# A change to a kernel

A Trainium2 kernel in raw Bass. Each change is traced through the code before it is run; then its result is given, and at the end why.

## The inputs

From the reference program:

~~~python
D_MODEL = 1024
BATCH = 1
SEQ = 256
DEPTH = 2
DEC_BATCH = 1
DEC_SEQ = 64
PAST_LEN = 512
CHUNK = 64
Q_BLOCK = 128
RET_HEADS = 4
RET_DK = D_MODEL // 16
RET_DV = 2 * RET_DK
DIFF_HEADS = 4
DIFF_DH = D_MODEL // 16
DIFF_DV = 2 * DIFF_DH
D_FF = ((8 * D_MODEL // 3 + 255) // 256) * 256
ROPE_THETA = 10000.0
EPS = 1e-6
N_SUB = 3
RET_QK_W = RET_HEADS * RET_DK
RET_V_W = RET_HEADS * RET_DV
DIFF_QK_W = DIFF_HEADS * 2 * DIFF_DH
DIFF_V_W = DIFF_HEADS * DIFF_DV
IN_SIZES = (RET_QK_W, RET_QK_W, RET_V_W, RET_V_W, DIFF_QK_W, DIFF_QK_W, DIFF_V_W)
D_IN = sum(IN_SIZES)
MIX_W = RET_V_W + DIFF_V_W
kernel_name = "hybrid_retention_diffattn_streaming_step"
_drawn_inputs = setup_inputs
def setup_inputs(seed: int = 0) -> dict:
    key = jax.random.key(seed)
    ks = jax.random.split(key, 20)
    f32 = jnp.float32
    nrm = lambda k, shp, s: jax.random.normal(k, shp, f32) * s
    return {
        "x_prompt": nrm(ks[0], (BATCH, SEQ, D_MODEL), 1.0),
        "x_sample": nrm(ks[1], (DEC_BATCH, DEC_SEQ, D_MODEL), 1.0),
        "cache_k": nrm(ks[2], (DEPTH, DEC_BATCH, PAST_LEN, DIFF_HEADS, 2, DIFF_DH), 1.0),
        "cache_v": nrm(ks[3], (DEPTH, DEC_BATCH, PAST_LEN, DIFF_HEADS, DIFF_DV), 1.0),
        "state_ret": nrm(ks[4], (DEPTH, DEC_BATCH, RET_HEADS, RET_DK, RET_DV), 0.5),
        "c_prompt": nrm(ks[5], (BATCH, D_MODEL), 1.0),
        "c_sample": nrm(ks[6], (DEC_BATCH, D_MODEL), 1.0),
        "w_ada": nrm(ks[7], (DEPTH, D_MODEL, N_SUB * 3 * D_MODEL), 0.5 * D_MODEL ** -0.5),
        "b_ada": nrm(ks[8], (DEPTH, N_SUB * 3 * D_MODEL), 0.01),
        "g_norm": 1.0 + nrm(ks[9], (DEPTH, N_SUB, D_MODEL), 0.01),
        "w_ff_up": nrm(ks[10], (DEPTH, 2, D_MODEL, 2 * D_FF), D_MODEL ** -0.5),
        "w_ff_down": nrm(ks[11], (DEPTH, 2, D_FF, D_MODEL), D_FF ** -0.5),
        "w_in": nrm(ks[12], (DEPTH, D_MODEL, D_IN), D_MODEL ** -0.5),
        "w_out": nrm(ks[13], (DEPTH, MIX_W, D_MODEL), MIX_W ** -0.5),
        "g_qk": 1.0 + nrm(ks[14], (DEPTH, 2, DIFF_DH), 0.01),
        "w_lambda": nrm(ks[15], (DEPTH, 4, DIFF_DH), 0.1),
        "g_sub": 1.0 + nrm(ks[16], (DEPTH, DIFF_DV), 0.01),
    }
def setup_inputs(seed=0):
    import zlib
    import numpy as np
    out = dict(_drawn_inputs(seed))
    spreads = {}
    factors = {'g_norm': 4.153, 'g_qk': 5.415, 'w_lambda': 8.0, 'g_sub': 23.549, 'cache_k': 8.0}
    for name, (base, spread) in spreads.items():
        noise = np.random.default_rng([zlib.crc32(name.encode()), seed]).standard_normal(out[name].shape)
        drawn = base * np.exp(spread * noise) if base else spread * noise
        out[name] = __import__('jax').numpy.asarray(drawn.astype(out[name].dtype))
    for name, factor in factors.items():
        out[name] = (out[name] * factor).astype(out[name].dtype)
    return out
~~~

## The kernel

This version passes the check below. Parts that the changes do not touch are left out, as marked.

~~~python
from contextlib import ExitStack
import concourse.bass as bass
from concourse import mybir
import numpy as np
F32 = mybir.dt.float32
F32R = mybir.dt.float32r
ALU = mybir.AluOpType
ACT = mybir.ActivationFunctionType
AX = mybir.AxisListType
P = 128
EPS = 1e-6
CHUNK = 64
# ... lines 13 to 19 left out
KB = D // P
D_FF = 2816
FB = D_FF // P
HEADS = 4
DH = 64
DV = 128
ROWS = [P, P, DEC]
COLS = [512, 512, 256]
TILE0 = [0, P, SEQ]
GROUPS = [(0, SEQ), (SEQ, TOK)]
UP, DOWN, IN, OUT = FB, KB, 12, 4
S_UP1, S_DOWN1, S_IN, S_OUT = 0, UP, UP + DOWN, UP + DOWN + IN
S_UP2 = S_OUT + OUT
S_DOWN2 = S_UP2 + UP
STEPS = S_DOWN2 + DOWN
W_STD = 8 * P
W_DOWN = FB // 2 * P
# ... lines 37 to 57 stand in the diff
        pairs = range(4 * g, 4 * g + 4)
        if is_summed(g):
            continue
        if g in PAIR_STEPS:
            out += [b for b in pairs if PAIR_STEPS[g][(b - 4 * g) // 2] == i]
        elif i == UP + DOWN:
            out += list(pairs)
    return out
def done_at(l, f, i):
    at = SUM_STEPS.index(i) if i in SUM_STEPS else len(SUM_STEPS)
    return [b // 4 for b in pairs_at(l, f, i) if b % 4 == 3 and i < UP + DOWN] + list(SUMMED[l, f][at:at + 1])
# ... lines 69 to 85 stand in the diff
    kind, b0, b1 = PARTS[q]
    return slice(b0 % 4, b0 % 4 + b1 - b0), slice(P * (b0 // 4), P * (b0 // 4) + P)
LOADS = [n for l in range(DEPTH) for f in range(2) for i in range(2, UP + DOWN + 1) for n in loads_at(l, f, i)]
SUM_LOADS = [n for n in LOADS if is_summed(n // 8)]
RQK, RV, RG, DQ, DK, DVAL = range(6)
IN_ORDER = [DK, DQ, DVAL, RQK, RV, RG]
TURN_AT = [12, 13, 14, 16, 17, 18, 19, 21, 24, 27, 38, 39, 42]
SCORES_AT = [22, 26, 30, 34, 38]
PROBS_AT = [27, 31, 35, 40, 44]
TURN_OWN_AT = [36, 40]
WEIGH_AT = [29, 33, 37, 42, 45]
RET_AT = [43, 46]
OWN_AT = 34
K_TILES, Q_TILES = (0, 1, 2), (1, 2, 0)
TURNS = len(TURN_AT)
# ... lines 101 to 104 left out
T_DC, T_DS, T_RC, T_RS = 136, 328, 520, 904
T_RET, T_QDEC, T_KDEC, T_CDEC = 1288, 2312, 2440, 2452
T_ALL = 2456
NEG = -1e30
def shape_tables():
# ... lines 110 to 117 left out
    for tile in range(3):
        pos = (np.arange(P) % DEC + PAST if tile == 2 else np.arange(P) + tile * P).astype(np.float32)
        a = (pos[:, None] * rope_freq[None, :]).astype(np.float64)
        t[:, T_DC + 64 * tile:T_DC + 64 * tile + 64] = np.concatenate([np.cos(a), np.cos(a)], 1)
# ... lines 122 to 125 left out
        for part, f in enumerate((1.0, DH ** -0.5)):
            o = 128 * tile + 64 * part
# ... lines 128 to 149 left out
def encoder(nc, x_prompt, x_sample, cache_k, cache_v, state_ret, c_prompt, c_sample, w_ada, b_ada, g_norm,
            w_ff_up, w_ff_down, w_in, w_out, g_qk, w_lambda, g_sub, tables, layer_consts,
# ... lines 152 to 166 left out
    with ExitStack() as ctx:
# ... lines 168 to 176 left out
        h_at = (nc.sbuf_base + 31) // 32 * 32
        h_hi = sb("h_hi", [P, KB, TOKS], F32R)
        h_lo = sb("h_lo", [P, KB, TOKS], F32R)
        tab = sb("tab", [P, T_ALL])
        ident = tab[:, T_ID:T_ID + P]
        ones = sb("ones", [P, P])
        pick = sb("pick", [P, 2, 2])
        silu_c = sb("silu_c", [P, 16])
# ... lines 185 to 204 left out
        g_hi = nc.alloc_sbuf_tensor_at("g_hi", [P, FB, TOK], F32R, offset=at)
        g_lo = nc.alloc_sbuf_tensor_at("g_lo", [P, FB, TOK], F32R, offset=at + FB * TOK * 4)
        after_g = at + 2 * FB * TOK * 4
        ada_raw = [nc.alloc_sbuf_tensor_at(f"ada_raw{s}", [P, 1024], F32, offset=after_g + 4096 * s) for s in range(RING)]
        at_rows = after_g + 4096 * RING
        ada_rows = nc.alloc_sbuf_tensor_at("ada_rows", [P, 256], F32, offset=at_rows)
        c_rows = nc.alloc_sbuf_tensor_at("c_rows", [16, P], F32, offset=at_rows)
        acc_end = nc.alloc_sbuf_tensor_at("acc_end", [P, 2, 1024], F32, offset=at_rows + 1024)
        lam_rows = nc.alloc_sbuf_tensor_at("lam_rows", [P, 256], F32, offset=at_rows + 1024)
        lam_prod = nc.alloc_sbuf_tensor_at("lam_prod", [P, 2, 64], F32, offset=at_rows + 2048)
        gqk_rows = nc.alloc_sbuf_tensor_at("gqk_rows", [P, 2, 64], F32, offset=at_rows + 2560)
        gsub_rows = nc.alloc_sbuf_tensor_at("gsub_rows", [P, P], F32, offset=at_rows + 3072)
        h_sample = nc.alloc_sbuf_tensor_at("h_sample", [P, KB, DEC], F32, offset=at_rows + 3584)
        first_raw = [nc.alloc_sbuf_tensor_at(f"first_raw{s}", [P, 1024], F32, offset=at + 12288 + 4096 * s)
                     for s in range(8 * FIRST_GROUPS - RING)]
        param_rows = nc.alloc_sbuf_tensor_at("param_rows", [72 + 24, DEPTH, P], F32, offset=at + 12288 + 4096 * 10)
        arena_size = (nc.sbuf_usable_end - at) // 32 * 8
        arena = early = nc.alloc_sbuf_tensor_at("arena", [P, arena_size], F32, offset=at)
# ... lines 223 to 229 left out
        y_nat = nc.alloc_sbuf_tensor_at("y_nat", [P, 3, D], F32, offset=h_at)
# ... lines 231 to 235 left out
        mix_hi_b = nc.alloc_sbuf_tensor_at("mix_hi_b", [P, KB, TOK], F32R, offset=mix_at)
        mix_lo_b = nc.alloc_sbuf_tensor_at("mix_lo_b", [P, KB, TOK], F32R, offset=mix_at + KB * TOK * 4)
        cache_t = region(4, PAST)
        probs_at = used[0]
        scratch = region(4, 512)
        region(1, 2 * 2 * (PAST + DEC) - 2048)
        nat_b = region(2, 512)
        att_at = used[0]
        nat_a, cos_buf = region(2, 512), region(2, 512)
        att = arena[:, att_at:att_at + 1792].rearrange("p (a b) -> p a b", a=1)
        rqk_raw = arena[:, att_at:att_at + 1536].rearrange("p (a b) -> p a b", a=3)
        state_out = rqk_nat.rearrange("p a b -> p (a b)")[:, 0:512].rearrange("p (a b) -> p a b", a=2)
        def tail(k, name, shape, o=0):
            return nc.alloc_sbuf_tensor_at(name, shape, F32, offset=w_at + k * FB * P * 4 + 2 * W_STD * 4 + o)
        cache_val = [tail(t, f"cache_val{t}", [P, PAST]) for t in range(4)]
# ... lines 251 to 256 stand in the diff
        ps = ctx.enter_context(nc.psum_tensor("ps", [P, 8, 512], F32))
        raw_landed = [sem(f"raw_landed{s}") for s in range(2)]
        hi_ready = sem("hi_ready")
        lo_ready = sem("lo_ready")
        step_done = sem("step_done")
        banks_free = sem("banks_free")
        ada_landed = [sem(f"ada_landed{s}") for s in range(RING)]
        ada_used = sem("ada_used")
        unit_summed, pick_ready = sem("unit_summed"), sem("pick_ready")
        acc_cleared = sem("acc_cleared")
        part_landed = [[sem(f"part_landed{q}_{n}") for n in range(4)] for q in range(len(PARTS))]
        part_used, part_copied, part_turned = sem("part_used"), sem("part_copied"), sem("part_turned")
        part_shift = sem("part_shift")
        rows_copied = sem("rows_copied")
        mod_turned = sem("mod_turned")
        mod_taken = sem("mod_taken")
        const_landed, tab_landed = sem("const_landed"), sem("tab_landed")
# ... lines 274 to 321 left out
        diff_sq, diff_out = sem("diff_sq"), sem("diff_out")
        ret_scored, ret_decayed = sem("ret_scored"), sem("ret_decayed")
        ret_done, ret_sq, ret_out = sem("ret_done"), sem("ret_sq"), sem("ret_out")
        state_done, state_copied = sem("state_done"), sem("state_copied")
        mix_turned, mix_hi, mix_lo = sem("mix_turned"), sem("mix_hi"), sem("mix_lo")
        y_turned, y_copied, y_middle = sem("y_turned"), sem("y_copied"), sem("y_middle")
        block = ctx.enter_context(nc.Block())
        def wait_apart(eng, which, value):
            eng.wait_ge(which, value)
            eng.sem_inc(passed, 1)
        def ada_slot(n):
            if n < RING or n >= 8 * FIRST_GROUPS:
                return ada_raw[(LOADS.index(n) if n >= RING else n) % RING]
            return first_raw[n - RING]
# ... lines 336 to 342 stand in the diff
                return raw_tails[:, :, 0:512]
            o = 256 * (2 * part + g)
            return w_tails[:, :, o:o + 256]
        def half_cols(s):
            s %= STEPS
            return W_DOWN if S_DOWN1 <= s < S_IN or s >= S_DOWN2 else W_STD
        def mod_col(g, sub, kind, kb):
            m = (sub * 3 + kind) * KB
            return mod[:, g, bass.ds(m + kb, 1)] if not isinstance(kb, int) else mod[:, g, m + kb:m + kb + 1]
        def block_of(a, i):
            return a[:, i, :] if isinstance(i, int) else a[:, bass.ds(i, 1), :].rearrange("p a b -> p (a b)")
        def halves(blocks):
            return blocks[:, :, SEQ:TOK].rearrange("p (a b) r -> p b a r", a=2)
        def mix_blocks(m):
# ... lines 357 to 394 left out
        def _(sp):
            for dst, src in ((tab[:, 0:T_DC], tables[:, 0:T_DC]), (c_rows[0:8, :], c_prompt.rearrange("b (k p) -> (b k) p", p=P)),
                             (c_rows[8:16, :], c_sample.rearrange("b (k p) -> (b k) p", p=P))):
                sp.dma_start(dst, src).then_inc(const_landed, 16)
            for t in range(3):
                src = x_prompt[0, t * P:(t + 1) * P, :] if t < 2 else x_sample[0]
                sp.dma_start(x_nat[0:ROWS[t], t, :], src).then_inc(x_landed, 16)
            def load(l, s, j, parts):
                nn = l * (STEPS // 2) + s // 2 + j
                wait_apart(sp, lo_ready, 4 * nn + 2 * (s % 2) + 2)
                for hf, (dst, src) in enumerate(parts):
                    if S_IN + 2 <= s < S_OUT + 2:
                        wait_apart(sp, sample_done, 2 * (l * IN + s - 2 - S_IN) + hf + 1)
                    sp.dma_start(raw[s % 2][:, dst[0]:dst[1]].rearrange("p (k c) -> p k c", k=dst[2]), src)\
# ... lines 409 to 418 left out
            def load_unit(n):
                if n >= 8 * FIRST_GROUPS:
                    place = LOADS.index(n)
                    before = LOADS[place - RING] if place >= RING else place
                    if is_summed(before // 8):
                        sp.wait_ge(unit_summed, SUM_LOADS.index(before) + 1)
                    else:
                        sp.wait_ge(ada_used, before + 1)
                layer, kind = ADA_GROUPS[n // 8]
                sp.dma_start(ada_slot(n)[:], ada_d[layer, :, n % 8, kind * D:(kind + 1) * D]).then_inc(ada_land(n)[0], 16)
            def load_params(l):
                wait_apart(sp, param_used, l + 1)
                if l > 0:
                    wait_apart(sp, ada_used, 8 * SUMMED[l - 1, 1][-1] + 8)
                for dst, src in (
                        (lam_rows[:], w_lambda[l].rearrange("a b -> (a b)").partition_broadcast(P)),
                        (gqk_rows[:], g_qk[l].rearrange("a b -> (a b)").partition_broadcast(P)),
# ... lines 436 to 443 stand in the diff
                        load_up(l, f, s0 + i, i, 0)
                    else:
                        if i == UP and len(SUMMED[l, f]) > 1:
                            wait_apart(sp, ada_used, 8 * SUMMED[l, f][1] + 8)
                        load_down(l, f, s0 + i, i - UP, 0)
                    for n in loads_at(l, f, i):
                        load_unit(n)
                    if f == 0 and i == PARAMS_AT - 1:
                        load_params(l)
                for v in range(2):
                    if f == 0:
                        load_in(l, v)
                    elif l < DEPTH - 1:
                        load(l, STEPS + v, 0, up_parts(DEPTH - 1, 0, v))
# ... lines 458 to 462 left out
            def load_part(q):
                kind, b0, b1 = PARTS[q]
                for n in range(8):
                    sp.dma_start(ada_slot(8 * (1 - kind) + n)[:, b0 * P:b1 * P],
                                 ada_d[0, :, n, kind * D + b0 * P:kind * D + b1 * P]).then_inc(part_landed[q][n // 2], 16)
                    if q == 0 and n == 1:
                        for l in range(DEPTH):
                            sp.dma_start(param_rows[0:72, l, :], b_ada[l].rearrange("(r p) -> r p", p=P))\
                                .then_inc(bias_landed, 16)
                            sp.dma_start(param_rows[72:96, l, :], g_norm[l].rearrange("s (k p) -> (s k) p", p=P))\
# ... lines 473 to 479 left out
            for l in range(DEPTH):
                load_ffn(l, 0, S_UP1)
                for n in loads_at(l, 0, UP + DOWN):
# ... lines 483 to 485 left out
                wait_apart(sp, mod_turned, FFN_GROUPS[l, 0][-1] + 1)
                sp.wait_ge(step_done, l * STEPS + S_IN + 2)
                sp.dma_start(scratch, ck_d[l]).then_inc(cache_landed, 16)
                for i in range(4, IN):
                    load_in(l, i)
                    if i == 5:
                        for t in range(4):
                            sp.dma_start(cache_val[t][:], cv_d[l][:, t, :]).then_inc(values_landed, 16)
                        sp.dma_start(state_in[:], st_d[l]).then_inc(state_landed, 16)
# ... lines 495 to 501 left out
            for half in range(2):
                cols = slice(512 * half, 512 * half + 512)
                for t in range(3) if half == 0 else (0, 1, 2):
                    if half and t == 1:
                        sp.wait_ge(y_middle, 1)
                    else:
                        sp.wait_ge(y_copied, 3 * half + t + 1 - (half and t == 2))
                    dst = y_prompt[0, t * P:(t + 1) * P, cols] if t < 2 else y_sample[0][:, cols]
                    sp.dma_start(dst, y_nat[0:ROWS[t], t, cols]).then_inc(y_landed, 16)
        @block.tensor
        def _(pe):
# ... lines 513 to 544 left out
            groups_c = silu_c[:].rearrange("p (g k) -> p g k", g=2)
            def ada_pair(b):
                group = b // 4
                if b % 4 == 0 and group >= 2:
                    wait_apart(pe, rows_copied, group - 1)
                for n in (2 * b, 2 * b + 1):
                    k = n % 8
                    pe.wait_ge(*ada_land(n))
                    for j in range(4):
                        mm = pe.matmul(ps[32 * j:32 * j + 2, 4 + group % 2, 0:256], groups_c[:, :, k],
                                       ada_slot(n)[:, 256 * j:256 * j + 256], start=(k == 0), stop=(k == 7))
                    mm.then_inc(ada_used, 1)
            def ada_sums(l, f, part):
                group = SUMMED[l, f][part]
                wait_apart(pe, rows_copied, group - 1)
                if l == 0 and f == 0:
# ... lines 561 to 567 stand in the diff
                        mm = pe.matmul(ps[32 * j:32 * j + 2, 4 + group % 2, 0:256], pick[:, g, :], acc[:, a, o:o + 256],
                                       start=(g == 0), stop=(g == 1))
                mm.then_inc(ada_used, 8)
            def part_units(q):
                kind, b0, b1 = PARTS[q]
                strips, cols = part_blocks(q)
                for n in range(8):
                    if n % 2 == 0:
                        pe.wait_ge(part_landed[q][n // 2], 32)
                    for b in range(b0, b1):
                        mm = pe.matmul(ps[32 * (b % 4):32 * (b % 4) + 2, 5 - kind, cols], groups_c[:, :, n],
                                       ada_slot(8 * (1 - kind) + n)[:, b * P:(b + 1) * P], start=(n == 0), stop=(n == 7))
                if q < len(PARTS) - 1:
                    mm.then_inc(part_used, 1)
                else:
                    mm.then_inc(ada_used, 8 * FIRST_GROUPS)
            def part_select(q):
# ... lines 585 to 591 left out
                mm = pe.matmul(ps[:, 7, 8 * q:8 * q + 8], ada_rows[rows, (1 - kind) * P:(2 - kind) * P],
                               tab[rows, T_SEL:T_SEL + 8], start=True, stop=True)
# ... lines 594 to 638 left out
            def select(group):
                wait_apart(pe, rows_copied, group + 1)
                if group:
                    wait_apart(pe, mod_taken, group)
                for c in range(2):
                    mm = pe.matmul(ps[:, 7, 8 * c:8 * c + 8], ada_rows[:, c * P:(c + 1) * P], tab[:, T_SEL:T_SEL + 8],
                                   start=True, stop=True)
                mm.then_inc(mod_turned, 1)
# ... lines 647 to 664 left out
            def ada_between(l, f, i):
                if (l, f, i) == (DEPTH - 1, 1, UP + 6):
                    turn_y(0)
                for group in selects_at(l, f, i):
                    select(group)
                if i in SUM_STEPS[:len(SUMMED[l, f])]:
                    ada_sums(l, f, SUM_STEPS.index(i))
                for b in pairs_at(l, f, i):
# ... lines 673 to 678 left out
                    return three(ps[:, 2 * u + hf, 0:TOKS], w_hi[u][:, o:o + P], w_lo[u][:, o:o + P],
                                 h_hi[:, k, :], h_lo[:, k, :], k == 0, k == KB - 1)
                for hf in range(2):
                    if hf == 1 and between:
                        between()
                    half_ready(l, s, j, hf)
                    for k in range(KB):
                        mm = block(hf, k)
                mm.then_inc(step_done, 1)
            def first_up_step(l, s, n, sq0):
                u = s % 2
                banks(l, s, 0)
                half_ready(l, s, 0, 0)
                half_ready(l, s, 0, 1)
                pe.wait_ge(shift_ready, n // 3 * 2 + (n % 3) // 2 + 1)
# ... lines 694 to 699 stand in the diff
                        pe.matmul(out, w_hi[u][:, o:o + P], h_hi[:, k, :], start=(k == 0), stop=False)
                        pe.matmul(out, w_lo[u][:, o:o + P], h_hi[:, k, :], start=False, stop=False)
                    pe.wait_ge(hl_ready, n * KB + k + 1)
                    for hf in range(2):
                        o, out = hf * W_STD + k * P, ps[:, 2 * u + hf, 0:TOKS]
                        mm = pe.matmul(out, w_hi[u][:, o:o + P], h_lo[:, k, :], start=False, stop=(k == KB - 1))
                mm.then_inc(step_done, 1)
            def down_step(l, s, j, f, first, between=None):
                u = s % 2
                banks(l, s, j)
                for hf in range(2):
                    if hf == 1 and between:
                        between()
                    half_ready(l, s, j, hf)
                    for kk in range(FB // 2):
                        k = hf * (FB // 2) + kk
                        if first:
                            pe.wait_ge(g_ready, (l * 2 + f) * FB + k + 3)
                        mm = three(ps[:, 2 * u, 0:TOK], w_hi[u][:, k * P:(k + 1) * P], w_lo[u][:, k * P:(k + 1) * P],
                                   g_hi[:, k, :], g_lo[:, k, :], k == 0, k == FB - 1)
                mm.then_inc(step_done, 1)
            def ffn(l, f, s0):
                if (l, f) == (0, 0):
                    first_steps()
                else:
                    first_up_step(l, s0, l * 3 + 2 * f, (l * 3 + 2 * f) * KB)
                    up_step(l, s0 + 1, 0)
                for i in range(2, UP):
                    up_step(l, s0 + i, 0, lambda: ada_between(l, f, i))
# ... lines 729 to 734 stand in the diff
                    sum_squares((l * 3 + 1) * KB, 2, begin=False)
# ... lines 736 to 742 stand in the diff
                if n == 1:
                    wait_apart(pe, mod_taken, FFN_GROUPS[l, 0][-1] + 1)
                for b in range(4 if rows == P else 2):
                    mm = pe.transpose(ps[:, turn_bank(n), b * P:(b + 1) * P], src[:, b * P:(b + 1) * P], ident)
                mm.then_inc(turned, 1)
            def turn_nth(l, n):
                if n < 4:
                    pe.wait_ge(cache_landed, 16 * l + 16)
                    turn(l, n, scratch[:, n, :], P)
                elif n < 10:
                    t = K_TILES[n - 4] if n < 7 else Q_TILES[n - 7]
                    wait_apart(pe, nat_ready, l * 9 + n - 3)
                    turn(l, n, (k_nat if n < 7 else q_nat)[:, t, :], ROWS[t])
                else:
                    t = n - 10
# ... lines 758 to 972 left out
            def attention_at(l, q):
                if q == 4:
                    select(FFN_GROUPS[l, 0][-1])
# ... lines 976 to 1032 left out
        def _(act):
            act.wait_ge(c_turned, 1)
            act.wait_ge(ones_ready, 1)
            act.activation(silu_c[:], ps[:, 7, 0:16], ACT.Silu).then_inc(c_silu, 1)
# ... lines 1037 to 1054 left out
            def copy_rows(group):
                act.wait_ge(ada_used, 8 * group + 8)
                if group:
                    act.wait_ge(mod_turned, group)
                act.activation(ada_rows[:], ps[:, 4 + group % 2, 0:256], ACT.Copy).then_inc(rows_copied, 1)
# ... lines 1060 to 1092 left out
            def norm_heads(l):
# ... lines 1094 to 1096 left out
                for kb in range(KB):
# ... lines 1098 to 1102 left out
                    if kb == 1:
                        copy_rows(FFN_GROUPS[l, 0][-1])
# ... lines 1105 to 1138 left out
            def ffn(l, f, s0):
                for i in range(UP):
                    if (l, f, i) == (0, 0, 0):
                        split(l, s0 + 2, 0, (0,))
                        silu_up(l, s0, 0, f, 0)
                        split(l, s0 + 2, 0, (1,))
                    else:
                        silu_up(l, s0 + i, 0, f, i)
                        split(l, s0 + i + 2)
                    for group in done_at(l, f, i):
                        copy_rows(group)
                    g_head(l, f, i)
                if f == 0:
                    act.wait_ge(lam_sums, l + 1)
                    act.activation(lam_s[:, 2:4], lam_s[:, 0:2], ACT.Exp).then_inc(lam_exp, 1)
                ready_sqrt()
                for m in range(DOWN):
                    if m == DOWN - 1:
# ... lines 1157 to 1166 stand in the diff
                act.wait_ge(turned, l * TURNS + n + 1)
                if n < 4:
                    dst, rows = cache_t[:, :, n * P:(n + 1) * P], P
                else:
                    t = K_TILES[n - 4] if n < 7 else Q_TILES[n - 7] if n < 10 else n - 10
                    rows = ROWS[t]
                    dst = k_t if n < 7 else q_t if n < 10 else rqk_t
                    dst = dst[:, :, TILE0[t]:TILE0[t] + P] if t < 2 else halves(dst)
                out = ps[:, turn_bank(n), :].rearrange("p (b r) -> p b r", b=4) if rows == P else \
                    ps[:, turn_bank(n), 0:4 * DEC].rearrange("p (b a r) -> p b a r", b=2, a=2)
                act.activation(dst, out, ACT.Copy).then_inc(turn_copied, 1)
            for l in range(DEPTH):
                if l == 0:
                    split(0, 0, 0, (0,))
                    first_square(4)
# ... lines 1182 to 1329 left out
        def _(dve):
# ... lines 1331 to 1336 left out
            dve.memset(eps_col[:], D * EPS)
            dve.memset(ones[:], 1.0).then_inc(ones_ready, 1)
            dve.memset(pick[:], 0.0)
            dve.drain()
            for g in range(2):
                last = dve.memset(pick[:, g, g:g + 1], 1.0)
            last.then_inc(pick_ready, 1)
            dve.wait_ge(x_copied, 3)
            dve.memset(ps[:, 4:6, 0:256], 0.0).then_inc(acc_cleared, 1)
            def split(l, s, j=0, halves_of=(0, 1)):
                nn = l * (STEPS // 2) + s // 2 + j
                w = half_cols(s)
                for hf in halves_of:
                    dve.wait_ge(hi_ready, 4 * nn + 2 * (s % 2) + hf + 1)
# ... lines 1351 to 1364 stand in the diff
                else:
                    last = dve.scalar_tensor_tensor(acc, unit, c, acc, ALU.mult, ALU.add)
                if g == 1:
                    last.then_inc(unit_summed, 1)
            def take(group):
                layer, kind = ADA_GROUPS[group]
                sub, what = divmod(kind, 3)
                m = slice(kind * KB, (kind + 1) * KB)
                dve.wait_ge(mod_turned, group + 1)
                dve.tensor_tensor(mod[:, :, m].rearrange("p g (j c) -> p g c j", c=2),
                                  ps[:, 7, 0:16].rearrange("p (c g j) -> p g c j", c=2, g=2),
                                  bias_t[:, layer, m].rearrange("p (j c) -> p c j", c=2).unsqueeze(1)
                                  .to_broadcast([P, 2, 2, 4]), ALU.add).then_inc(mod_taken, 1)
                dve.drain()
                if what == 1:
                    gain = gain_t[:, layer, sub * KB:(sub + 1) * KB].unsqueeze(1).to_broadcast([P, 2, KB])
                    dve.tensor_tensor(mod[:, :, m], mod[:, :, m], gain, ALU.mult)
                    dve.drain()
                elif what == 2 and sub != 1:
                    dve.tensor_scalar(mod[:, :, m], mod[:, :, m], 0.5, None, ALU.mult)
                    dve.drain()
            def take_part(q):
# ... lines 1387 to 1394 left out
                added = dve.tensor_tensor(mod[:, :, m], ps[:, 7, 8 * q:8 * q + 8].rearrange("p (g j) -> p g j", g=2)[:, :, strips],
                                          bias_t[:, 0, m].unsqueeze(1).to_broadcast([P, 2, b1 - b0]), ALU.add)
                if last:
                    added.then_inc(mod_taken, FIRST_GROUPS)
                dve.drain()
                if kind == 1:
                    gain = gain_t[:, 0, blocks].unsqueeze(1).to_broadcast([P, 2, b1 - b0])
# ... lines 1402 to 1442 left out
            def shift_columns(n):
                m = n % 3 * 3 * KB
                shift = mod[:, :, m:m + KB].rearrange("p g k -> p k g")
                dve.tensor_copy(h_hi[:, :, TOK:TOKS], shift)
                dve.drain()
                dve.tensor_tensor(h_lo[:, :, TOK:TOKS], shift, h_hi[:, :, TOK:TOKS], ALU.subtract).then_inc(shift_ready, 1)
# ... lines 1449 to 1468 left out
                kb = m + mj if not isinstance(mj, int) else m + mj
                for g, (a, b) in enumerate(GROUPS):
                    xa = x[:, kb, a:b] if isinstance(kb, int) else \
                        x[:, bass.ds(kb, 1), a:b].rearrange("p a b -> p (a b)")
                    last = dve.scalar_tensor_tensor(xa, ps[:, bank, a:b], mod_col(g, sub, 2, kb), xa,
                                                    ALU.mult, ALU.add)
                last.then_inc(x_ready, 1)
            def down_evac(l, f, m, j=0):
                s = (S_DOWN1, S_DOWN2)[f] + m
                nn = l * (STEPS // 2) + s // 2 + j
                dve.wait_ge(step_done, 2 * nn + s % 2 + 3)
                update(l, s, j, 2 * (s % 2), 2 * f, m, 2 * j)
                dve.drain().then_inc(banks_free, 1)
            def ffn(l, f, s0):
# ... lines 1483 to 1489 stand in the diff
                        split(l, s0 + 2, 0, (1,))
# ... lines 1491 to 1521 stand in the diff
                    dve.drain()
                    dve.tensor_reduce(lam_s[:, 0:2], lam_prod[:], AX.X, ALU.add).then_inc(lam_sums, 1)
                    dve.tensor_scalar(gsub_c[:], gsub_rows[:], layer_c[:, 1:2], None, ALU.mult)
                if PARAMS_AT < i <= PARAMS_AT + 6:
                    part, t = divmod(i - PARAMS_AT - 1, 3)
                    g = gqk_rows[:, part, :]
                    dve.scalar_tensor_tensor(rope_c[:, part, t, :], tab[:, T_DC + 64 * t:T_DC + 64 * t + 64],
                                             DH ** 0.5, g, ALU.mult, ALU.mult)
                    for o in range(2):
                        dve.scalar_tensor_tensor(rope_s[:, part, t, 32 * o:32 * o + 32],
                                                 tab[:, T_DS + 64 * t + 32 * o:T_DS + 64 * t + 32 * o + 32],
                                                 DH ** 0.5, g[:, 32 - 32 * o:64 - 32 * o], ALU.mult, ALU.mult)
            def lam_last(l):
                dve.wait_ge(lam_exp, l + 1)
# ... lines 1536 to 1570 left out
            for l in range(DEPTH):
                if l == 0:
                    split(0, 0, 0, (0,))
                    scale_tail(0, 0)
                    scale_tail(0, 1)
                    split(0, 0, 0, (1,))
                    scale_tail(0, 2)
                    scale_tail(0, 3)
                    take_part(1)
                    split(0, 1)
                    take_part(2)
                    scale_tail(0, 4)
                    scale_tail(0, 5)
                    take_part(3)
                    rstd_of(0)
                    take_part(4)
                    scale_tail(0, 6)
# ... lines 1588 to 1593 stand in the diff
                def rope(i):
                    tiles, dst, part = ((K_TILES, k_nat, 1), (Q_TILES, q_nat, 0))[i // 2]
                    def sums(j):
                        c = i // 2 * 3 + j
                        dve.wait_ge(nat_sq, l * 6 + c + 1)
                        w = COLS[tiles[j]]
                        group_sums(small[:, 32 + 8 * (c % 2):32 + 8 * (c % 2) + w // DH], nat_b[:, c % 2, 0:w], w // DH, DH)
                    def scaled(j):
                        t, c = tiles[j], i // 2 * 3 + j
                        w, nb = COLS[t], COLS[t] // DH
                        sm = small[:, 32 + 8 * (c % 2):32 + 8 * (c % 2) + nb]
                        power_back(l * 12 + c + 1, sm)
                        na = nat_a[:, c % 2, 0:w].rearrange("p (n w) -> p n w", n=nb)
                        dve.tensor_tensor(na, ps[:, i // 2 * 3 + t, 0:w].rearrange("p (n w) -> p n w", n=nb),
                                          sm.unsqueeze(2).to_broadcast([P, nb, DH]), ALU.mult)
                        dve.drain()
                    def turned_by(j):
# ... lines 1611 to 1614 left out
                        rotate(d, na, rope_s[:, part, t, :].unsqueeze(1).to_broadcast([P, nb, DH]), None, False, c)
                        dve.tensor_tensor(na, na, rope_c[:, part, t, :].unsqueeze(1).to_broadcast([P, nb, DH]),
# ... lines 1617 to 1641 left out
                def rope_ret(t):
                    dve.wait_ge(rqk_copied, l * 3 + (t + 1) % 3 + 1)
                    for q in range(COLS[t] // 256):
# ... lines 1645 to 1647 left out
                        c4 = tab[:, T_RC + o:T_RC + o + 64].unsqueeze(1).to_broadcast([P, HEADS, DH])
                        s4 = tab[:, T_RS + o:T_RS + o + 64].unsqueeze(1).to_broadcast([P, HEADS, DH])
# ... lines 1650 to 1654 left out
                def decay_keys():
                    dve.drain()
                    for t in range(2):
                        kd = tab[:, T_KDEC + 4 * t:T_KDEC + 4 * t + 4].unsqueeze(2).to_broadcast([P, HEADS, DH])
                        dve.tensor_tensor(k_dec[:, t, :].rearrange("p (n w) -> p n w", n=HEADS),
                                          rqk_nat[:, t, 256:512].rearrange("p (n w) -> p n w", n=HEADS), kd, ALU.mult)
                    for a in range(2):
                        kd = tab[DEC:P, T_KDEC + 8 + 2 * a:T_KDEC + 10 + 2 * a].unsqueeze(2).to_broadcast([DEC, 2, DH])
# ... lines 1663 to 1666 left out
                def decay(a):
# ... lines 1668 to 1670 left out
                    rd = tab[:, T_RET:T_RET + 1024].rearrange("p (h n) -> p h n", h=HEADS)
# ... lines 1672 to 1677 left out
                    if a == 1:
                        last = dve.tensor_tensor(q_dec[:], rqk_t[:, 0:2, SEQ:TOK],
                                                 tab[:, T_QDEC:T_QDEC + 128].rearrange("p (a n) -> p a n", a=2), ALU.mult)
# ... lines 1681 to 1760 left out
                take(FFN_GROUPS[l, 0][-1])
# ... lines 1762 to 1808 left out
                for a in range(2):
                    last = dve.scalar_tensor_tensor(state_out[:, 1, a * DV:(a + 1) * DV], state_in[:, a, :],
                                                    tab[:, T_CDEC + a:T_CDEC + a + 1], ps[:, 3, 256 + a * DV:256 + (a + 1) * DV],
# ... lines 1812 to 1815 left out
                for i in range(OUT):
# ... lines 1817 to 1821 left out
                    if i == 0:
                        shift_columns(l * 3 + 2)
# ... lines 1824 to 1833 left out
        def _(pool):
# ... lines 1835 to 1841 left out
            def ffn(l, f, s0):
                for m in range(DOWN - 2):
                    if m and (f == 0 or l < DEPTH - 1):
                        add_squares(KB + (l * 3 + 2 * f) * KB, m)
                if f == 1 and l < DEPTH - 1:
                    for m in range(DOWN - 2, DOWN):
# ... lines 1848 to 1854 left out
            for l in range(DEPTH):
# ... lines 1856 to 1873 left out
                for part, dst in ((0, sp_d), (1, ss_d)):
                    store(dst[l], state_out[:, part, :].rearrange("p (a e) -> p a e", a=2), out_landed)
# ... lines 1876 to 1885 left out
def kernel(**inputs):
# ... lines 1887 to 1891 left out
    named += [("tables", shape_tables()), ("layer_consts", layer_tables())]
    for name, a in named:
        arrays[f"in_{name}"] = a
        args.append(nc.dram_tensor(f"in_{name}", a.shape, mybir.dt.from_np(a.dtype), kind="ExternalInput").ap())
    for i, shape in enumerate(_OUTS):
        args.append(nc.dram_tensor(f"out_{i}", shape, F32, kind="ExternalOutput").ap())
# ... lines 1898 to 1900 left out
~~~

## The check

Each version is built for the chip and then run in the instruction-level simulator with its race detector on. The run must end, and the outputs must be finite and agree with the reference within bounds. A version can fail by a data race, a semaphore race, a deadlock, NaN or inf, wrong values, a read of memory that it has not written, or a refusal by the build. The simulator fills memory that was never written with NaN and refuses most reads of bytes that still belong to an earlier tile.

## Change 1, to the kernel above

~~~diff
--- before.py
+++ after.py
@@ -37,21 +37,23 @@
 KINDS = 9
 RING = 6
 BATCH = 2
-ADA_GROUPS = [(0, 1), (0, 0)] + [(0, k) for k in range(2, 9)] + [(1, k) for k in range(9)]
+ADA_GROUPS = [(0, 1), (0, 0)] + [(0, k) for k in range(2, 9)] + [(1, 1), (1, 0)] + [(1, k) for k in range(2, 9)]
 FIRST_GROUPS = 2
 FFN_GROUPS = {(0, 0): range(2, 8), (0, 1): range(8, 12), (1, 0): range(12, 17), (1, 1): range(17, 18)}
 LAST_PAIRS = 4
-SUMMED = {(0, 0): (3, 5, 6), (0, 1): (8, 10, 11), (1, 0): (12, 14, 15), (1, 1): (17,)}
-PAIR_STEPS = {2: (5, 7), 4: (12, 14), 9: (12, 15), 13: (12, 15)}
-FIRST_SUM, SUM_EVERY = 1, 8
+SUMMED = {(0, 0): (3, 4, 5, 6), (0, 1): (8, 9, 10, 11), (1, 0): (12, 13, 14, 15), (1, 1): (17,)}
+PAIR_STEPS = {2: (5, 7)}
+FIRST_SUM = 1
 PARAMS_AT = 10
-SUM_STEPS = (10, 18, 26)
+SUM_STEPS = (10, 18, 25, 29)
 AHEAD = 2
 def is_summed(group):
     return any(group in of for of in SUMMED.values())
-def sum_part(l, f, i):
-    part, k = divmod(i - FIRST_SUM, SUM_EVERY)
-    return (part, k) if i >= FIRST_SUM and part < len(SUMMED[l, f]) else None
+def sums_at(l, f, i):
+    if i < FIRST_SUM:
+        return []
+    units = [i - FIRST_SUM] if i < UP else [UP - FIRST_SUM + 2 * (i - UP) + j for j in range(2)]
+    return [divmod(u, 8) for u in units if u < 8 * len(SUMMED[l, f])]
 def pairs_at(l, f, i):
     out = []
     for g in FFN_GROUPS[l, f]:
@@ -69,17 +71,14 @@
 def selects_at(l, f, i):
     return done_at(l, f, i - 2)
 def loads_at(l, f, i):
-    out = []
-    now = sum_part(l, f, i - AHEAD)
-    if now:
-        out.append(8 * SUMMED[l, f][now[0]] + now[1])
+    out = [8 * SUMMED[l, f][part] + k for part, k in sums_at(l, f, i - AHEAD)]
     if i < UP + DOWN:
         pairs = pairs_at(l, f, i)
         late = pairs_at(l, f, UP + DOWN)
-        if late and i >= UP + DOWN - 3:
-            pairs = pairs + [late[i - UP - DOWN + 3]]
+        if i == UP + DOWN - 1:
+            pairs = pairs + late[:2]
     else:
-        pairs = pairs_at(l, f, i)[3:]
+        pairs = pairs_at(l, f, i)[2:]
     return out + [n for b in pairs for n in (2 * b, 2 * b + 1)]
 PARTS = [(kind, b0, b1) for b0, b1 in ((0, 4), (4, 6), (6, 8)) for kind in (1, 0)]
 def part_blocks(q):
@@ -251,6 +250,7 @@
         q_dec = tail(0, "q_dec", [P, 2, DEC], PAST * 4)
         state_in = tail(4, "state_in", [P, 2, DV])
         k_dec = tail(5, "k_dec", [P, 3, 256])
+        acc_h = nc.alloc_sbuf_tensor_at("acc_h", [P, 2, 1024], F32, offset=h_at)
         w_tails = tail(2, "w_tails", [P, 4, FB * P])
         raw_tails = tail(0, "raw_tails", [P, 2, FB * P])
         probs_t = nc.alloc_sbuf_tensor_at("probs_t", [P, 2, 5 * P], F32, offset=tf_at)
@@ -336,7 +336,9 @@
         def ada_land(n):
             place = LOADS.index(n)
             return ada_landed[place % RING], 16 + 16 * (place // RING)
-        def acc_of(part, g):
+        def acc_of(f, part, g):
+            if part == 3:
+                return acc_h[:, g:g + 1, :] if f == 0 else tab[:, T_DC + 1024 * g:T_DC + 1024 * g + 1024].unsqueeze(1)
             if part == 2:
                 return acc_end[:, g:g + 1, :]
             if part == 1 and g == 1:
@@ -436,8 +438,7 @@
                         (gsub_rows[:], g_sub[l].partition_broadcast(P)),
                         (layer_c[:], layer_consts[l].partition_broadcast(P))):
                     sp.dma_start(dst, src).then_inc(param_landed, 16)
-                if l < 1:
-                    sp.dma_start(tab[:, T_DC:], tables[:, T_DC:]).then_inc(tab_landed, 16)
+                sp.dma_start(tab[:, T_DC:], tables[:, T_DC:]).then_inc(tab_landed, 16)
             def load_ffn(l, f, s0):
                 for i in range(2, UP + DOWN):
                     if i < UP:
@@ -561,7 +562,7 @@
                     wait_apart(pe, pick_ready, 1)
                 wait_apart(pe, unit_summed, SUM_LOADS.index(8 * group + 7) + 1)
                 for g in range(2):
-                    acc = acc_of(part, g)
+                    acc = acc_of(f, part, g)
                     cols = acc.shape[2]
                     for j in range(4):
                         a, o = divmod(256 * j, cols)
@@ -694,6 +695,8 @@
                 for k in range(KB):
                     if k == KB - 1 and sq0:
                         sum_squares(sq0, 0)
+                        if n == 3:
+                            select(SUMMED[0, 1][3])
                     pe.wait_ge(hh_ready, n * KB + k + 1)
                     for hf in range(2):
                         o, out = hf * W_STD + k * P, ps[:, 2 * u + hf, 0:TOKS]
@@ -729,6 +732,7 @@
                 for m in range(KB):
                     down_step(l, s0 + UP + m, 0, f, m == 0, lambda: ada_between(l, f, UP + m))
                 if f == 0:
+                    select(SUMMED[l, f][3])
                     late = pairs_at(l, f, UP + DOWN)
                     ada_pair(late[0])
                     sum_squares((l * 3 + 1) * KB, 2, end=False)
@@ -736,7 +740,7 @@
                     for b in late[1:]:
                         ada_pair(b)
                 else:
-                    wait_apart(pe, mod_taken, FFN_GROUPS[l, f][-1] + 1)
+                    wait_apart(pe, mod_taken, SUMMED[l, f][:3][-1] + 1)
             def turn(l, n, src, rows):
                 if n >= 2:
                     wait_apart(pe, turn_copied, l * TURNS + (n - 1 if n < 10 else n))
@@ -1157,10 +1161,14 @@
                         tail_blocks(l, f, m)
                     if f == 0 or m < 6 or l < DEPTH - 1:
                         split(l, s0 + UP + m + 2)
-                    for group in done_at(l, f, UP + m):
-                        copy_rows(group)
+                    if m < DOWN - 2:
+                        for group in done_at(l, f, UP + m):
+                            copy_rows(group)
                     if m < DOWN - 1:
                         tail_blocks(l, f, m)
+                    if m == DOWN - 2:
+                        for group in done_at(l, f, UP + m) + done_at(l, f, UP + m + 1):
+                            copy_rows(group)
                     if (l, f, m) == (DEPTH - 1, 1, 6):
                         copy_y(0, range(3))
             def copy_turned(l, n):
@@ -1351,14 +1359,11 @@
                     cols = slice(hf * w, (hf + 1) * w)
                     dve.tensor_tensor(w_lo[s % 2][:, cols], raw[s % 2][:, cols], w_hi[s % 2][:, cols], ALU.subtract)\
                         .then_inc(lo_ready, 1)
-            def sum_unit(l, f, i, g):
-                if not sum_part(l, f, i):
-                    return
-                part, k = sum_part(l, f, i)
+            def sum_unit(l, f, part, k, g):
                 n = 8 * SUMMED[l, f][part] + k
                 if g == 0:
                     dve.wait_ge(*ada_land(n))
-                acc, c = acc_of(part, g), silu_c[:, g * KB + k:g * KB + k + 1]
+                acc, c = acc_of(f, part, g), silu_c[:, g * KB + k:g * KB + k + 1]
                 unit = ada_slot(n)[:].rearrange("p (a b) -> p a b", b=acc.shape[2])
                 if k == 0:
                     last = dve.tensor_scalar(acc, unit, c, None, ALU.mult)
@@ -1483,7 +1488,8 @@
                 scales = f == 1 and l < DEPTH - 1
                 for i in range(UP):
                     gate_scaled(l, s0 + i, 0, f, i)
-                    sum_unit(l, f, i, 0)
+                    for part, k in sums_at(l, f, i):
+                        sum_unit(l, f, part, k, 0)
                     if (l, f, i) == (0, 0, 0):
                         split(l, s0 + 2, 0, (0,))
                         gate_product(l, s0, 0, f, 0)
@@ -1491,31 +1497,36 @@
                     else:
                         gate_product(l, s0 + i, 0, f, i)
                         split(l, s0 + i + 2)
-                    sum_unit(l, f, i, 1)
+                    for part, k in sums_at(l, f, i):
+                        sum_unit(l, f, part, k, 1)
                     g_tail(l, f, i)
                     for group in selects_at(l, f, i):
                         take(group)
                     if f == 0:
                         params(l, i)
-                if scales:
-                    shift_columns(l * 3 + 3)
                 for m in range(DOWN):
                     down_evac(l, f, m)
                     if scales and m == 7:
                         scale_tail(l * 3 + 3, m)
                     if m < 6 or m == 6 and (f == 0 or l < DEPTH - 1) or m == 7 and f == 1 and l < DEPTH - 1:
                         split(l, s0 + UP + m + 2)
-                    for g in range(2):
-                        sum_unit(l, f, UP + m, g)
+                    for part, k in sums_at(l, f, UP + m):
+                        for g in range(2):
+                            sum_unit(l, f, part, k, g)
+                        dve.drain()
                     for group in selects_at(l, f, UP + m):
                         take(group)
+                        if scales and group == SUMMED[l, f][2]:
+                            shift_columns(l * 3 + 3)
                     if scales and m < 7:
                         scale_tail(l * 3 + 3, m)
                     if f == 0 and m == 1:
                         lam_last(l)
+                if f == 0:
+                    take(SUMMED[l, f][3])
             def params(l, i):
                 if i == PARAMS_AT:
-                    dve.wait_ge(tab_landed, 16)
+                    dve.wait_ge(tab_landed, 16 * l + 16)
                     dve.wait_ge(param_landed, 64 * l + 64)
                     lr = lam_rows[:].rearrange("p (a b c) -> p a b c", a=2, b=2)
                     dve.tensor_tensor(lam_prod[:], lr[:, :, 0, :], lr[:, :, 1, :], ALU.mult)
@@ -1588,6 +1599,7 @@
                     scale_tail(0, 7)
                     take_part(5)
                 else:
+                    take(SUMMED[0, 1][3])
                     rstd_of(l * 3)
                 ffn(l, 0, S_UP1)
                 norm(l)
~~~

### Trace

1. Hunks, in order.
- Constants: layer 1's groups become (1,1),(1,0),(1,2..8); `SUMMED` has four parts per half except (1,1); sum steps are 10, 18, 25, 29; `sums_at` gives two units per down step.
- `selects_at`/`loads_at`: load order of the 6-slot ada ring; late pairs 2+2.
- `acc_h`: [P,2,1024] F32 over `h_hi`. `acc_of(f, part, g)`: part 3 is `acc_h` or `tab[:, T_DC..]`.
- `load_params`: `tab` reloaded per layer.
- PE: `ada_sums` call; `select(SUMMED[0, 1][3])` in `first_up_step`; `select` after the f=0 down loop; `mod_taken` wait of 11 instead of 12.
- ACT: the last `copy_rows` moves into m=6.
- DVE: unit loops, an added drain, `shift_columns` moved, two new `take`s, `tab_landed` threshold `16 * l + 16`.

2. Unit schedule. UP=22, DOWN=8, FIRST_SUM=1. i=1 gives unit 0 and i=21 gives unit 20. i=22 gives 21,22; i=23 gives 23,24; i=24: 25,26; i=25: 27,28; i=26: 29,30; i=27: 31 only, as 32 fails `u < 8 * len(...)`. Parts complete at i=8, 16, 23, 27. Sums run at 10, 18, 25, 29, each later than its last unit. For (1,1) only units 0..7 exist and `SUM_STEPS[:1]` is step 10.

3. Is group order still ascending? (0,0): group 2 done at 7; 3, 4, 5, 6 at 10, 18, 25, 29; 7 is late. (0,1): 8, 9, 10, 11. (1,0): 12..15, then 16. (1,1): 17. The increments `mm.then_inc(ada_used, 8)` therefore meet `8 * group + 8` in sequence. Selects fall at 9, 12, 20, 27; the fourth would be 31, outside the loop, hence the explicit calls. None is selected twice.

4. Does the ring deadlock? SP at i=29 loads n=55, then 56..59. Six places earlier are units 25, 26, 27, 28, 29 of the sum stream, consumed by DVE at i=24, 24, 25, 25, 26. Unit 29 was issued by SP at i=28, whose own slot waited for unit 23 (DVE i=23). At i=30, n=60..63 wait for units 30, 31 and for `ada_used` 57 and 58, which `ada_pair(late[0])` supplies. Early trip: i=5 loads n=26 and 16..19; n=19 takes place 6 and waits only for unit 24 of DVE i=1. At i=7, n=20..23 wait for PE pairs at step 5. No wait points forward.

5. At i=22 SP waits `ada_used, 8 * SUMMED[l, f][1] + 8`: 40 for (0,0), reached by group 4's sum inside step 18. Step 18's weights were issued long before, so this closes.

6. Step 29, f=0. PE's `ada_sums` needs unit 31, from DVE at m=5, which waits on step 27. ACT at m=6 runs its step-30 split and `tail_blocks`, then `copy_rows(6)` waiting for `ada_used` 56 and `mod_turned` 6. Step 29's own splits were made by ACT at m=5 and DVE at m=5, and its bank is freed at m=5. `select(5)` is in step 27, fed by ACT's copy at m=3. So PE does not need ACT past m=6. After the loop `select(6)` waits `rows_copied` 7 and `mod_taken` 6; DVE's closing `take` waits `mod_turned` 7. No cycle appears.

7. (0,1) to layer 1. ACT copies group 11 at m=6, PE selects it in `first_up_step` at k=7, and DVE's `take` blocks before `rstd_of(3)`. Could PE need DVE beyond that `take`? PE must pass `shift_ready` 3, `hh_ready` for k=0..6 and `hl_ready` for k=0..6. `shift_columns(3)` runs at m=5 after `take(10)`; `scale_tail` runs for m=0..7 before the layer ends; the two splits are made at m=6 and m=7. The squares feeding `sum_squares(sq0, 0)` are added by Pool, though the ACT and Pool bodies are partly left out. On the printed lines PE reaches the select.

8. Are the right mod columns present? Group 9 is (1,1), taken at i=20, before `scale_tail` at m=0. Group 10 is (1,0), taken at i=27, and `shift_columns(3)` reads kind 0 immediately after `take`, whose plain path ends in `dve.drain()`. Group 11 is (1,2), a gate used only in layer 1's down steps. Layer 0's kind 8 is group 8, taken at i=12, and is not overwritten by 9..11. Values agree.

9. `acc_h` over `h_hi`: 8192 bytes against at least 8*320*4=10240, so it stays inside. First write is at i=23, after `down_evac(1)` has waited for a down step; PE finishes matmuls in program order per the Trainium skill's TensorE page, so every up-step read of `h_hi` is over. The next writer of `h_hi` is in the attention norm: ACT after `copy_rows(6)`, behind the matmul that reads `acc_h`. Whether f=0's `tail_blocks` writes `h_hi` is in lines left out; the DVE side has `scales` false there. `shift_columns` of (0,1) is no conflict, because f=1 uses `tab`.

10. `tab` as accumulator: 136+2048=2184 is below T_ALL=2456, and T_ID/T_SEL lie below 136. DVE writes it in (0,1) after its own layer-0 rope and decay reads. PE reads it at step 29. The reload in `load_params(1)` follows `wait_apart(sp, ada_used, 8 * SUMMED[l - 1, 1][-1] + 8)`, that is 96, group 11's sum. DVE then waits 32 before reading. `NaN` cannot enter: unit k=0 is a `tensor_scalar` that overwrites.

11. `acc_end` overlays `lam_rows` and `gqk_rows`. Part 2 starts at i=17; `params` last reads at i=16, on the same engine, with the g_tail and other work between. The starting step equals the earlier one.

12. Same-engine hazards. The skill says a DVE read after write needs separation. Two units per down step share `acc`, and the new `dve.drain()` after each pair of g closes that. In up steps gate work lies between units of one g. Shapes: part 3 gives [P,1,1024]; `unit` rearranged with b=1024 is [P,1,1024]; `divmod(256 * j, 1024)` gives a=0. Operands are SBUF F32 and legal.

13. PSUM. Sums use bank 4+group%2 after `rows_copied, group - 1`, so the older occupant was copied. `select` in bank 7 waits `mod_taken, group`. In `first_up_step` it follows `sum_squares` on the same queue; the bank of that sum is left out, as is any bank-7 use by it after the f=0 select while DVE's `take` reads.

14. Forecast. No printed line yields a failure. The riskiest new access is the accumulator in `tab` and its reload, closed by the `ada_used` 96 wait and `tab_landed` 32; next is `acc_h` over `h_hi`, closed by `copy_rows(6)`. Residual risk sits in unseen waits of `tail_blocks`. A pass is expected.

Verdict before the run: it passes the check (chance of passing: 75 in 100).

### Result

The version passed the check.

## Why change 1 passed

A near version deadlocked:

~~~text
DeadlockException: Deadlock detected!
simulate(): machine quiescent with 13 timeline(s) still parked — deadlock:
  Core 0: PE waits for DVE, DVE waits for SP, SP waits for PE.
  Core 0: PE is stuck at I-3220 (EventSemaphore, just before kernel.py:569): unit_summed (Sem113) is 31 and must be >= 32. DVE I-13098 (TensorScalarPtr, kernel.py:1371) would add 1, but comes 1 instruction after I-13097, where DVE is stuck; 72 more instructions would add to it.
  Core 0: DVE is stuck at I-13097 (TensorScalarPtr, kernel.py:1371): ada_landed1 (Sem107) is 112 and must be >= 128. SP I-368 (DMACopy, kernel.py:430) would add 16, but SP is stuck at it; 14 more instructions would add to it.
[cut]
~~~

From that version to this one:

~~~diff
--- before.py
+++ after.py
@@ -76,8 +76,8 @@
         pairs = pairs_at(l, f, i)
         late = pairs_at(l, f, UP + DOWN)
-        if late and i >= UP + DOWN - 3:
-            pairs = pairs + [late[i - UP - DOWN + 3]]
+        if i == UP + DOWN - 1:
+            pairs = pairs + late[:2]
     else:
-        pairs = pairs_at(l, f, i)[3:]
+        pairs = pairs_at(l, f, i)[2:]
     return out + [n for b in pairs for n in (2 * b, 2 * b + 1)]
 PARTS = [(kind, b0, b1) for b0, b1 in ((0, 4), (4, 6), (6, 8)) for kind in (1, 0)]
~~~

The place most easily broken is the six-slot ada ring late in the first half, where group 7's units 56 to 63 share slots with the sum units.

Message: PE waits for `unit_summed` 32, DVE for `ada_landed1` 128, and SP cannot issue the load. That load is n=55 at place 43 (31 sum units, 8 of group 2, then 56 to 59): 43 % 6 = 1 and 16 + 16·7 = 128. In the near version `late[i - UP - DOWN + 3]` put 56, 57 at i=27 and 58, 59 at i=28, so n=55 reuses the slot of n=56. `sp.wait_ge(ada_used, before + 1)` then asks for 57, which comes only from `ada_pair(late[0])` after the down loop, while PE sits in group 6's sum at step 29 waiting for n=55. The cycle is PE, DVE, SP, PE.

Here `if i == UP + DOWN - 1` places 56 to 59 behind n=55. It takes place 39 and waits for place 33, unit 25, `unit_summed` 26, which DVE makes at i=24, ahead of step 29.

The older kernel was protected because its last sum unit was loaded at i=26, before any late pair at i=27. The rule, from the code and the message: a ring slot's wait must not need an instruction behind the load's consumer.

On a chip. No chip run of this version is shown, and a pass in the simulator leaves that open.

The trace in hindsight. Step 4 decided it: it traced "n=55, then 56..59" back to units 25 to 29, and n=60..63 to units 30, 31 and `ada_used` 57 and 58; each recounts correctly. It did not test the order of late loads that the near version used. One detail of step 11 is false: `g_tail` of i=16 runs before `params(l, 16)`, so only `gate_scaled` of i=17 lies between the last read of `gqk_rows` and the first write of part 2; the conclusion stands, as `gate_scaled` ends in a `dve.drain()`. No other step is contradicted by the printed lines. Steps 7, 9, 10 and 13 rest partly on left-out lines: Pool's squares, `tail_blocks`, the place of T_SEL, and bank 7. The pass settles those doubts for the simulator only.

To carry over. When a change moves the last consumers of a shared load ring later, rerun the load order and check, for each load, that the release of the slot it reuses comes from an instruction ahead of the one that waits for that load.
